# A change to a kernel

A Trainium2 kernel in raw Bass. Each change is traced through the code before it is run; then its result is given, and at the end why.

## The inputs

From the reference program:

~~~python
D_MODEL = 2048
BATCH = 1
SEQ = 128
DEPTH = 2
DEC_BATCH = 1
DEC_SEQ = 256
PAST_LEN = 128
GRID_W = 64
HEAD_DIM = 128
A_Q_HEADS = 8
A_KV_HEADS = 2
B_HEADS = 8
A_WIDTH = A_Q_HEADS * HEAD_DIM
A_KV_WIDTH = A_KV_HEADS * HEAD_DIM
B_WIDTH = B_HEADS * HEAD_DIM
L0_WIDTH = A_WIDTH + B_WIDTH
L0_IN = A_WIDTH + 2 * A_KV_WIDTH + 3 * B_WIDTH + L0_WIDTH
NA_WIN_H = 8
NA_WIN_W = 16
MLA_HEADS = 16
Q_LORA = 512
KV_LORA = 512
QK_NOPE = 128
QK_ROPE = 64
V_DIM = 128
L1_WIDTH = MLA_HEADS * V_DIM
L1_IN = Q_LORA + KV_LORA + QK_ROPE + L1_WIDTH
Q_BLOCK = 128
ROPE_THETA = 10000.0
EPS = 1e-6
NEG_INF = -1e30
kernel_name = 'hybrid_diffusion_prefix_step'
_drawn_inputs = setup_inputs
def setup_inputs(seed: int = 0) -> dict:
    key = jax.random.key(seed)
    ks = jax.random.split(key, 28)
    f32 = jnp.float32
    def nrm(k, shape, scale=1.0):
        return jax.random.normal(k, shape, f32) * scale
    def gain(k, n):
        return 1.0 + 0.05 * jax.random.normal(k, (n,), f32)
    D = D_MODEL
    return {
        'x_prompt': nrm(ks[0], (BATCH, SEQ, D)),
        'x_sample': nrm(ks[1], (DEC_BATCH, DEC_SEQ, D)),
        'cache_l0_a_k': nrm(ks[2], (DEC_BATCH, PAST_LEN, A_KV_HEADS, HEAD_DIM)),
        'cache_l0_a_v': nrm(ks[3], (DEC_BATCH, PAST_LEN, A_KV_HEADS, HEAD_DIM)),
        'cache_l0_b_k': nrm(ks[4], (DEC_BATCH, PAST_LEN, B_HEADS, HEAD_DIM)),
        'cache_l0_b_v': nrm(ks[5], (DEC_BATCH, PAST_LEN, B_HEADS, HEAD_DIM)),
        'cache_l1_ckv': nrm(ks[6], (DEC_BATCH, PAST_LEN, KV_LORA)),
        'cache_l1_krope': nrm(ks[7], (DEC_BATCH, PAST_LEN, QK_ROPE)),
        'c': nrm(ks[8], (DEC_BATCH, D)),
        'c_ctx': nrm(ks[9], (D,)),
        'l0_norm': gain(ks[10], D),
        'l0_ada_w': nrm(ks[11], (D, 3 * D), 0.5 * D ** -0.5),
        'l0_ada_b': nrm(ks[12], (3 * D,), 0.02),
        'l0_w_in': nrm(ks[13], (D, L0_IN), D ** -0.5),
        'l0_q_norm': gain(ks[14], HEAD_DIM),
        'l0_k_norm': gain(ks[15], HEAD_DIM),
        'l0_rpb': nrm(ks[16], (B_HEADS, 2 * NA_WIN_H - 1, 2 * NA_WIN_W - 1), 0.2),
        'l0_w_out': nrm(ks[17], (L0_WIDTH, D), L0_WIDTH ** -0.5),
        'l1_norm': gain(ks[18], D),
        'l1_ada_w': nrm(ks[19], (D, 3 * D), 0.5 * D ** -0.5),
        'l1_ada_b': nrm(ks[20], (3 * D,), 0.02),
        'l1_w_in': nrm(ks[21], (D, L1_IN), D ** -0.5),
        'l1_q_a_norm': gain(ks[22], Q_LORA),
        'l1_w_q_b': nrm(ks[23], (Q_LORA, MLA_HEADS * (QK_NOPE + QK_ROPE)), Q_LORA ** -0.5),
        'l1_kv_a_norm': gain(ks[24], KV_LORA),
        'l1_w_kv_b': nrm(ks[25], (KV_LORA, MLA_HEADS * (QK_NOPE + V_DIM)), KV_LORA ** -0.5),
        'l1_w_out': nrm(ks[26], (L1_WIDTH, D), L1_WIDTH ** -0.5),
        'final_norm': gain(ks[27], D),
    }
def setup_inputs(seed=0):
    import zlib
    import numpy as np
    out = dict(_drawn_inputs(seed))
    spreads = {}
    factors = {'cache_l0_a_k': 8.0,
     'cache_l0_a_v': 8.0,
     'cache_l0_b_k': 38.88,
     'cache_l0_b_v': 32.144,
     'cache_l1_ckv': 5.829,
     'cache_l1_krope': 8.0,
     'l0_q_norm': 8.0,
     'l0_rpb': 64.0,
     'l1_q_a_norm': 8.0,
     'l1_w_q_b': 2.676}
    for name, (base, spread) in spreads.items():
        noise = np.random.default_rng([zlib.crc32(name.encode()), seed]).standard_normal(out[name].shape)
        drawn = base * np.exp(spread * noise) if base else spread * noise
        out[name] = __import__('jax').numpy.asarray(drawn.astype(out[name].dtype))
    for name, factor in factors.items():
        out[name] = (out[name] * factor).astype(out[name].dtype)
    return out
~~~

## The kernel

This version passes the check below. Parts that the changes do not touch are left out, as marked.

~~~python
from contextlib import ExitStack
import numpy as np
import concourse.bass as bass
from concourse import mybir
F32 = mybir.dt.float32
F32R = mybir.dt.float32r
ALU = mybir.AluOpType
ACT = mybir.ActivationFunctionType
X = mybir.AxisListType.X
P = 128
D = 2048
KT = D // P
CH = 512
NT = 3
# ... lines 15 to 17 left out
GRID_W = 64
# ... lines 19 to 24 left out
SLOT = 1024
SPC = KT * CH // SLOT
KPS = SLOT // CH
RAW_RING, HI_RING, ADA_RING = 6, 3, 7
ADA_PAIRS = 5
# ... lines 30 to 36 stand in the diff
SC0 = HEAD ** -0.5
SC1 = (HEAD + ROPE) ** -0.5
GROUP = 4
LATENT = TOK - P
UNITS = GROUP * NT
# ... lines 42 to 45 left out
N_A, N_B, N_OUT, N_GATE, N_H = 2, 2, D // CH, D // CH, 4
EARLY = 12
LAST = 3
Y_CUT = D // 2
W_KV = 0
W_QA = W_KV + SPC
W_A = W_QA + SPC
W_B = W_A + N_A * 2 * SPC
W_O0 = W_B + (N_B * 4 - 1) * SPC
# ... lines 55 to 98 left out
RES_0, ROWS_0 = 1, 1
# ... lines 100 to 112 left out
def need(eng, sem, count):
    if count > 0:
        eng.wait_ge(sem, count)
# ... lines 116 to 122 left out
        self.before = Pair(index - 1) if index > 0 else None
# ... lines 124 to 135 left out
def build(nc, t_in, t_out):
    ctx = ExitStack()
    with ctx:
# ... lines 139 to 196 left out
        rows = sb("rows", [P, 6, CH])
# ... lines 198 to 230 left out
        gathered = sb("gathered", [P, 8])
        column = sb("column", [P, 33])
# ... lines 233 to 241 stand in the diff
        ada_flat = ada.rearrange("p r n -> p (r n)")
        ada_pair = [ada_flat[:, 2 * q * SLOT:2 * (q + 1) * SLOT] for q in range(3)]
# ... lines 244 to 251 left out
        AD = bank("ada_bank")
        S = [bank("scores0"), bank("scores1")]
        TB = bank("turned")
        OB = bank("attended")
        BX = [S[0], S[1], TB, OB]
        PAIR_BANKS = G + [AD]
        QUERY_BANKS = [G[0], G[1], AD, G[2]]
        QB = [S[0], S[1], OB]
# ... lines 260 to 268 left out
        v_in = [sem(f"v_in{i}") for i in range(V_RING)]; v_used = sem("v_used")
        gv_in = [sem(f"gv_in{i}") for i in range(V_RING)]; gv_used = sem("gv_used")
        column_set = sem("column_set"); summed = sem("summed")
        rows_free = sem("rows_free")
# ... lines 273 to 276 left out
        evac = sem("evac")
# ... lines 278 to 286 left out
        gate_done = sem("gate_done")
# ... lines 288 to 297 left out
        o_made = sem("o_made"); o_gated = sem("o_gated"); o_hi = sem("o_hi"); o_low = sem("o_low")
        grow_out = sem("grow_out"); gbc_in = sem("gbc_in"); res_in = sem("res_in")
        res_done = sem("res_done"); x1_out = sem("x1_out"); x1_last = [sem(f"x1_last{t}") for t in range(NT)]; y_left = sem("y_left"); y_right = sem("y_right"); gained = sem("gained")
        y_out = sem("y_out"); fn_in = sem("fn_in"); lc_in = sem("lc_in"); gain_in = sem("gain_in")
        x1_dram = nc.dram_tensor("x1_scratch", [P, NT, D], F32, kind="Internal").ap()
# ... lines 303 to 321 stand in the diff
        sums_at += [W_O0 + j for j in sorted(sums_in_out)]
        V_END = len(SUMS) * KT
# ... lines 324 to 358 left out
        def _(sp):
# ... lines 360 to 374 left out
            for e in range(1, SLICES):
                for half in range(2):
                    load_w(2 * e - 2 + half)
                    for q in range(2):
                        load_ada(SPC // 2 * e + 2 * half + q)
            load_w(W_A - 2)
            load_w(W_A - 1)
# ... lines 382 to 387 left out
            def load_spare():
                for n, place in enumerate(spare):
                    sp.dma_start(place, t_in["ada_all"][3 * HALVES + n]
# ... lines 391 to 398 stand in the diff
                at = 3 * HALVES + 2 * (KT - V_GATE + v % V_GATE) + v // V_GATE
                sp.dma_start(gate_ring[:, v % V_RING, :], t_in["ada_all"][at]).then_inc(gv_in[v % V_RING], 16)
            for w in range(W_A, W_A + 2):
                load_w(w)
            sp.wait_ge(ada_used, 2 * HALVES)
            in_order = list(visits)
            load_visit(visits[in_order[0]])
            for v in range(V_RING):
                load_sum(v)
            for w in range(W_A + 2, W_END):
                load_w(w)
                slot = w - RAW_RING
                if slot in in_order[:-1]:
                    load_visit(visits[in_order[in_order.index(slot) + 1]])
                for v in range(V_RING, V_END):
                    if sums_at[v - V_RING] == slot:
                        load_sum(v)
                if slot == W_O0 + 2 * SPC:
# ... lines 417 to 424 left out
            for t in range(NT):
# ... lines 426 to 430 left out
                sp.dma_start(out[:, Y_CUT:D], u[:, t, Y_CUT:D]).then_inc(y_out, 16)
            sp.wait_ge(y_out, 96)
        @block.tensor
        def _(pe):
# ... lines 435 to 467 left out
            def query_parts(w, m, n, bank_free):
                for at in range(SPC * HALF_BLOCKS * n // UNITS, SPC * HALF_BLOCKS * (n + 1) // UNITS):
# ... lines 470 to 473 left out
                    if k == 0 and b != 2:
                        pe.wait_ge(evac, m + min(b, NT - 1) + 1 - NT)
# ... lines 476 to 536 left out
            def ada_visit(slot):
                if slot not in visits:
                    return
                q = visits[slot]
                if q == 0:
                    need(pe, rows_free, ROWS_0)
                    need(pe, slice_copied, SLICES)
                for i in range(VISIT):
                    k, half = 2 * q + i // 2, i % 2
                    p = VISIT * q + i
                    landed(pe, p_in, p)
                    for gg in range(2):
# ... lines 549 to 560 stand in the diff
                if k == SHARED - 1:
                    last.then_inc(spare_used, 1)
            def add_partitions(bank_, half, sums):
                for gg in range(2):
                    g = 2 * half + gg
                    for v in range(2):
# ... lines 567 to 579 stand in the diff
                pe.wait_ge(x_free, X_QN)
                for half in range(2):
                    last = add_partitions(S[0], half, [[gate_acc[:, half, v, gg * CH:(gg + 1) * CH]
                                                        for gg in range(2)] for v in range(2)])
                last.then_inc(summed, 1)
            def ada_slice(e, visits):
                for v in visits:
                    if v == 0:
                        need(pe, slice_copied, e)
                    for half in range(2):
                        at = SPC * e + 2 * v + half
                        landed(pe, ada_in, at // 2)
                        slot = ada_pair[at // 2 % ADA_PAIRS][:, at % 2 * SLOT:(at % 2 + 1) * SLOT]
                        for kk in range(KPS):
                            k = 4 * v + 2 * half + kk
                            g = k % 4
                            last = pe.matmul(AD[32 * g:32 * g + 32, :], silu_c[:, k, :],
                                             slot[:, kk * CH:(kk + 1) * CH],
                                             start=(v == 0), stop=(v == 3), tile_position=(0, 32 * g))
                        last.then_inc(ada_used, 1)
            def gather_slice(e):
                need(pe, slice_copied, e + 1)
                need(pe, t_free, T_M + e)
                turn(TB, [rows[:, e % 2, b * P:(b + 1) * P] for b in range(4)]).then_inc(t_done, 1)
            def turn_tokens(k):
                if k >= len(QB):
                    before = k - len(QB)
# ... lines 607 to 632 left out
            def gate_slot(i, j):
# ... lines 634 to 636 left out
                for b in range(GROUP):
                    if j == 0:
                        pe.wait_ge(evac, M_G + i * GROUP + b - 3)
# ... lines 640 to 699 left out
            def first_chunks(e, c, tiles=range(NT)):
                if e == 0 and c == 1:
                    for half in range(2):
                        pe.wait_ge(x0_free[half], KT // 2)
# ... lines 704 to 719 left out
            for i in range(N_A):
# ... lines 721 to 741 left out
                for n in range(UNITS):
# ... lines 743 to 749 left out
                    for piece in (2 * n, 2 * n + 1) if i < N_A - 1 else ():
                        j = piece // NT
                        chunk_slot((W_A + SPC + j + i * (2 * SPC)), j, m + NT, tiles=[piece % NT])
                    if i == N_A - 1:
                        query_parts(W_A + SPC + i * (2 * SPC), m + NT, n, (rows_free, ROWS_0 + 1))
                    for j in beside(n):
                        ada_visit(W_A + SPC + j + i * (2 * SPC))
                attend_a(UNITS - 1)
            for i in range(N_B):
                w0, m = W_B + i * 4 * SPC, (M_B + i * M_B_PER)
                tau, n0 = (T_B + i * T_B_PER), (N_UB + i * UNITS)
                for j in range(3 * SPC):
                    if j == 3 * SPC - 1:
                        need(pe, t_free, tau + GROUP)
                        if i == N_B - 1:
                            pe.wait_ge(x_free, X_U0 + EARLY)
# ... lines 766 to 773 stand in the diff
                        need(pe, evac, m + NT)
                        pe.wait_ge(kc_in, 16 * (i + 1))
                        b = token_blocks(stage[1], h * P)
                        turn_in(tau + h, [b[0], kcache[:, h * P:(h + 1) * P], b[1], b[2]])
                    if i == N_B - 1 and early_u0(j):
# ... lines 779 to 787 left out
                for n in range(UNITS):
                    prob_turn(n0 + n, n % NT, tau + (GROUP + n))
                    if n + 2 < UNITS:
# ... lines 791 to 793 left out
                    if i == N_B - 1:
                        out_tile(X_U0, W_O0, M_O0, n)
                    else:
                        query_parts(w0 + 3 * SPC, m + (3 * NT), n, (evac, m))
                attend_b(UNITS - 1)
            finish_turned_chunk(X_U0, W_O0, M_O0, UNITS // NT, N_UH, T_H)
            for i in range(N_OUT - 1):
# ... lines 801 to 809 stand in the diff
            first_latent_chunk()
# ... lines 811 to 817 stand in the diff
                if k > 0:
                    pe.matmul(*low, start=False, stop=False)
                last = pe.matmul(AD[:, 0:TOK], kr_pair[:, k].rearrange("p s n -> p (s n)"), act_hi[:, k, :],
# ... lines 821 to 824 left out
            for i in range(N_GATE - 1):
                for j in range(SPC):
                    gate_slot(i, j)
                    if i == 0 and j == 0:
                        pe.wait_ge(evac, M_KR + 1)
# ... lines 830 to 836 stand in the diff
            for j in range(SPC):
                gate_slot(N_GATE - 1, j)
# ... lines 839 to 845 left out
            def rope_chunk(c):
# ... lines 847 to 849 left out
                for j in range(R_SLOTS):
# ... lines 851 to 853 left out
                    for t in range(NT):
                        if j == 0:
                            pe.wait_ge(evac, m + t + 1 - 4)
# ... lines 857 to 866 left out
            def turn_rope(index):
                c = index // 4
                pe.wait_ge(evac, M_R + (c + 1) * NT)
# ... lines 870 to 873 left out
            def pair_product(g, c):
# ... lines 875 to 880 left out
                pe.wait_ge(evac, g.m + c + 1 - 4)
# ... lines 882 to 949 left out
            def pair_attention(g, following):
                for t in range(NT):
# ... lines 952 to 960 left out
                    if following is None:
                        if t == 0:
                            pe.wait_ge(pair_low, PAIR_PRODUCTS * 2 * N_H - 1)
# ... lines 964 to 975 left out
                    if following is None:
                        if t == 0:
                            pe.wait_ge(pair_low, PAIR_PRODUCTS * 2 * N_H)
# ... lines 979 to 1003 left out
        def _(act):
# ... lines 1005 to 1039 left out
            def evacuate(m, w, outs, scale=1.0, banks=G):
                for t, out in enumerate(outs):
                    tile_done(m, w, t)
                    copy(out, banks[t][:], scale).then_inc(evac, 1)
            def copy_queries(m, w):
                for h in range(GROUP):
# ... lines 1046 to 1049 left out
                    copy(qT[:, h, :], QUERY_BANKS[h][:, 0:TOK]).then_inc(evac, 1)
            def evacuate_gate(m, w, col, tiles=range(NT), banks=G):
                for t in tiles:
                    tile_done(m, w, t)
                    copy(u[:, t, col:col + CH], banks[t][:], 0.5)
                    act.activation(stage[1][:, t, :], banks[t][:], ACT.Tanh, scale=0.5).then_inc(evac, 1)
# ... lines 1056 to 1074 left out
            def square_sums(rows_, sizes, at, width, before):
                for t, tile in enumerate(sizes):
                    if before + t > 0:
                        act.wait_ge(ss_ready, before + t)
# ... lines 1079 to 1088 left out
            def copy_slice(e):
                act.wait_ge(ada_used, SPC * (e + 1))
                need(act, t_done, T_M + e - 1)
                copy(rows[:, e % 2, :], AD[:]).then_inc(slice_copied, 1)
# ... lines 1093 to 1117 left out
            act.wait_ge(evac, NT)
# ... lines 1119 to 1122 left out
            for i in range(N_A):
                m, tau, n0 = (M_A + i * (2 * NT)), (T_A + i * T_A_PER), (N_UA + i * UNITS)
                for j in range(SPC):
# ... lines 1126 to 1133 left out
                    if j == 1:
# ... lines 1135 to 1138 left out
                        copy(k_group, v4[:, :, slice(i * HEAD, i * HEAD + HEAD)]).then_inc(group_copied, 1)
# ... lines 1140 to 1168 left out
            for i in range(N_B):
                m, tau = (M_B + i * M_B_PER), (T_B + i * T_B_PER)
                n0 = (N_UB + i * UNITS)
                for j in range(3 * SPC):
# ... lines 1173 to 1188 left out
                    if i == N_B - 1:
                        for k in early_u0(j):
                            turned_high(X_U0 + k, act_hi[:, k, :], TOK)
# ... lines 1192 to 1198 stand in the diff
                        evacuate_gate(m + (2 * NT), w_gate, i * CH + N_A * CH, [0, 1])
                    prob_copy(n0 + n, n % NT, tau + (GROUP + n))
                    if n + 2 < UNITS:
                        exponent(n0 + (n + 2), (n + 2) % NT, NEAR)
                    if n == 0:
                        evacuate_gate(m + (2 * NT), w_gate, i * CH + N_A * CH, [2])
                    for j in beside(n) if i < N_B - 1 else []:
# ... lines 1206 to 1209 left out
                    if i == N_B - 1 and n % NT == 1:
                        split_hi(W_O0 + 2 + n // NT)
            def chunk_squares(i, res, sums, tiles=range(NT)):
                cols = slice(i * CH, i * CH + CH)
# ... lines 1214 to 1245 left out
            act.wait_ge(v_used, V_END)
# ... lines 1247 to 1264 left out
            for c in range(2):
                for j in range(4 if c == 0 else 0, SPC):
                    if j == SPC - 1 and c == 0:
                        evacuate(M_QL, (W_QL + j), [stage[0][:, t, :] for t in range(NT)])
                    if j == SPC - 1 and c == 1:
                        act.wait_ge(vb_out, N_B * 16)
                        evacuate((M_QL + NT), (W_QL + SPC + j), [v4[:, kt, :] for kt in KEY_TILE])
                    split_hi(W_QL + c * SPC + j + 2)
            for t in range(NT):
                act.wait_ge(evac, M_QL + 1 + t)
# ... lines 1275 to 1277 left out
            copy(krot, AD[:, 0:TOK]).then_inc(evac, 1)
            split_hi(W_G + 1)
            for t in range(NT):
                act.wait_ge(evac, M_QL + NT + 1 + t)
                act.wait_ge(ss_ready, SS_LAT - 2 * NT + 1 + t)
                act.activation(stage[1][:, t, :], v4[:, KEY_TILE[t], :], ACT.Square,
                               accum_out=ss[:, NT + t:NT + t + 1]).then_inc(ss_ready, 1)
            for i in range(N_GATE):
# ... lines 1286 to 1292 stand in the diff
                            turned_high(X_CKV + j - 4, ckv_hi[:, j - 4, :], KEYS)
                    split_hi(W_G + i * SPC + j + 2)
                act.wait_ge(gate_done, (N_A + N_B) * NT + i * GROUP)
# ... lines 1296 to 1298 left out
                for b in range(GROUP):
# ... lines 1300 to 1306 left out
                    act.activation(gate_tanh[:, b, :], PAIR_BANKS[b][:, 0:TOK], ACT.Tanh, scale=0.5)\
                        .then_inc(evac, 1)
            turned_high(X_KR, kr_hi[:], KEYS)
            act.wait_ge(gate_done, (N_A + N_B) * NT + N_GATE * GROUP)
# ... lines 1311 to 1317 left out
            def rope_high(index):
                act.wait_ge(x_done, X_R + (index if index < 6 else 7) + 1)
                for h in range(2):
                    high, _, half = stack_halves(index, h)
                    copy(high, bank_of(X_R + index)[half, 0:TOK]).then_inc(rope_hi, 1)
            def pair_out(g, c):
# ... lines 1324 to 1330 left out
                if c < 2:
                    copy(qT[:, h + c, 0:P], bank_[:, 0:P], SC1)
                    copy(q_hi[:, h + c, P:TOK], bank_[:, P:TOK], SC1).then_inc(evac, 1)
                elif c < 4:
                    copy(kT[:, h + c - 2, 0:P], bank_[:, 0:P])
                    copy(k_hi[:, h + c - 2, P:KEYS], bank_[:, P:KEYS]).then_inc(evac, 1)
                elif c == 4:
                    copy(v4[:, 0, h * P:(h + 2) * P], bank_[:, 0:2 * P])
                    copy(v_hi[:, 1, h * P:(h + 2) * P], bank_[:, 2 * P:4 * P]).then_inc(evac, 1)
                else:
                    copy(v_hi[:, 2:4, h * P:(h + 2) * P],
                         bank_[:].rearrange("p (t d) -> p t d", t=2)).then_inc(evac, 1)
# ... lines 1343 to 1353 left out
            def turned_p_high(g, n):
                if n < 4:
                    need(act, o_made, 4 * (g.index - 1) + 3 + n % 2)
                if g.index == N_H and n == 2:
                    act.wait_ge(o_low, 2 * N_H)
# ... lines 1359 to 1364 left out
            def pair_attention(g, following):
                for t in range(NT):
# ... lines 1367 to 1373 left out
                    after, m = (g, n + 2) if t < NT - 1 else (following, 0)
# ... lines 1375 to 1405 left out
            def scale_left(t):
                act.wait_ge(rstd_ready, POW_Y + t + 1)
                act.wait_ge(gained, (N_OUT - 1) * NT)
                part = u[:, t, 0:Y_CUT]
                copy(part, part, rstd[:, t:t + 1]).then_inc(y_left, 1)
# ... lines 1411 to 1421 left out
        def _(dve):
# ... lines 1423 to 1461 left out
            def modulation(first, third, gain):
                for which in range(2):
                    x = first + which
                    dve.wait_ge(x_done, x + 1)
                    for v in range(2):
                        part = BX[x % 4][:].rearrange("p (j g q) -> p q g j", j=4, g=4)[:, v]
# ... lines 1468 to 1480 left out
            def modulation_slice(e):
                need(dve, t_done, T_M + e + 1)
                at = slice(KPS * e, KPS * (e + 1))
# ... lines 1484 to 1493 left out
            def add_rows(third_at, used, count):
                dve.wait_ge(used, count)
                dve.wait_ge(rows_in, 8 * 16)
                rows_at = rows[:, third_at, :]
                dve.tensor_tensor(rows_at, AD[:], rows_at, ALU.add).then_inc(rows_free, 1)
            def add_sums(third_at, part, bank_, count):
# ... lines 1500 to 1507 stand in the diff
                    return dve.tensor_scalar(out, slot, scalar, None, ALU.mult)
# ... lines 1509 to 1525 stand in the diff
                half, k = at // V_GATE, at % V_GATE
                landed(dve, gv_in, at)
                need(dve, gv_used, at)
                for v in range(2):
                    acc = gate_acc[:, half, v, :]
                    last = add_product(acc, gate_ring[:, at % V_RING, :], KT - V_GATE + k, v,
# ... lines 1532 to 1544 left out
            def token_sum(t, squares):
# ... lines 1546 to 1549 left out
                dve.tensor_scalar(ms[:, t:t + 1], total, 1.0 / D, EPS, ALU.mult, ALU.add).then_inc(ms_ready, 1)
            def last_residual(t, m, w_end):
# ... lines 1552 to 1555 left out
                dve.tensor_tensor(stage[0][:, t, :], G[t][:], gate_bc[:, min(t, 1), D - CH:D], ALU.mult)\
                    .then_inc(evac, 1)
                dve.wait_ge(evac, m + t + 1)
# ... lines 1559 to 1619 left out
            def finish_gate(m, gates, col, tiles=range(NT)):
                for t in tiles:
                    need(dve, evac, m + t + 1)
                    at = u[:, t, col:col + CH]
                    dve.scalar_tensor_tensor(out=at, in0=stage[1][:, t, :], scalar=1.0, in1=at,
                                             op0=ALU.add, op1=ALU.mult).then_inc(gate_done, 1)
                need(dve, gate_done, gates + tiles[-1] + 1)
            def finish_turned_gate(i):
                for b in range(GROUP):
                    at = gated[:, i * GROUP + b, :]
                    dve.wait_ge(evac, M_G + i * GROUP + b + 1)
                    dve.scalar_tensor_tensor(out=at, in0=gate_tanh[:, b, :], scalar=1.0, in1=at,
                                             op0=ALU.add, op1=ALU.mult).then_inc(gate_done, 1)
                dve.wait_ge(gate_done, (N_A + N_B) * NT + (i + 1) * GROUP)
# ... lines 1634 to 1639 left out
            def finish_turned_chunk(x, xh, w, first):
                split_lo(w + first + 2)
                for k in range(EARLY, KT):
# ... lines 1643 to 1648 stand in the diff
                own.add(dve.tensor_scalar(gain_q[:], gain_q[:], SC0, None, ALU.mult))
                for t in range(NT):
# ... lines 1651 to 1708 left out
            for half in range(2):
                dve.wait_ge(x0_free[half], KT // 2)
# ... lines 1711 to 1721 left out
            for i in range(N_A):
                m, tau, n0 = (M_A + i * (2 * NT)), (T_A + i * T_A_PER), (N_UA + i * UNITS)
                for j in range(SPC):
# ... lines 1725 to 1760 left out
                    if j in sums_in_a:
                        for v in range(2):
                            part_product(i * SPC + sums_in_a[j], v)
                for n in range(UNITS):
                    if n + 2 < UNITS:
# ... lines 1766 to 1770 left out
                    for j in beside(n):
                        split_lo(W_A + SPC + j + 2 + i * (2 * SPC))
                    part_product(i * SPC + 2 + n // 2, n % 2)
                output(n0 + (UNITS - 1), NT - 1, i * CH + (GROUP - 1) * P)
                if i == 0:
                    add_rows(2, p_used, P_END)
            for i in range(N_B):
                m, tau = (M_B + i * M_B_PER), (T_B + i * T_B_PER)
                n0, col = (N_UB + i * UNITS), (N_A + i) * CH
                if i == 0:
                    dve.wait_ge(o_done, n0)
# ... lines 1782 to 1789 stand in the diff
                        maximum(n0 + 1, 1, 0, True)
                    split_lo(W_B + i * 4 * SPC + j + 2)
                    if j in sums_in_b[i]:
                        for v in range(2):
                            part_product(sums_in_b[i][j], v)
                    if i == N_B - 1:
                        for k in early_u0(j):
                            low_block(X_U0, XH_U0, k)
                for n in range(UNITS):
                    if n + 2 < UNITS:
                        maximum(n0 + (n + 2), (n + 2) % NT, (n + 2) // NT, True)
                    if 1 <= n <= NT:
                        finish_gate(m + (2 * NT), ((N_A + i) * NT), col, [n - 1])
                    if n > 0:
                        output(n0 + (n - 1), (n - 1) % NT, col + (n - 1) // NT * P)
                    for j in beside(n) if i < N_B - 1 else []:
                        split_lo(W_B + (i * 4 + 3) * SPC + j + 2)
                    if i == 0 and n in sums_in_units:
                        part_product(sums_in_units[n], n % 2)
                    if i == N_B - 1 and n % NT == 2:
# ... lines 1810 to 1816 stand in the diff
            dve.wait_ge(res_in, 32)
            residual(0)
            for i in range(1, N_OUT - 1):
                for j in range(SPC):
                    split_lo(W_O0 + i * SPC + j + 2)
                    if SPC * i + j in sums_in_out:
                        for v in range(2):
                            part_product(sums_in_out[SPC * i + j], v)
                dve.wait_ge(evac, M_O0 + (i + 1) * NT)
                dve.wait_ge(res_in, 32 * (i + 1))
                residual(i * CH)
# ... lines 1828 to 1834 stand in the diff
            def trunk_sum(t):
                token_sum(t, SS_OUT0 + (N_OUT - 1) * NT)
# ... lines 1837 to 1841 left out
            first, rest = slice(0, D - CH), slice(D - CH, D)
# ... lines 1843 to 1916 left out
            for i in range(N_GATE - 1):
                for j in range(3 if i == 0 else 0, SPC):
# ... lines 1919 to 1925 stand in the diff
                if j < 4:
                    turned_low(X_QN + j, qn_hi[:, j, :], qn_lo[:, j, :], TOK, XH_QN + j)
# ... lines 1928 to 1932 left out
            def rope_low(index):
                for h in range(2):
                    high, low, half = stack_halves(index, h)
                    dve.wait_ge(rope_hi, 2 * index + h + 1)
                    last = dve.tensor_tensor(low, bank_of(X_R + index)[half, 0:TOK], high.bitcast(F32),
                                             ALU.subtract)
                last.then_inc(x_free, 1)
            for c in range(2):
                split_lo(W_R + c * R_SLOTS + 2)
                for t in range(1, NT):
                    dve.wait_ge(evac, M_R + c * NT + t + 1)
# ... lines 1944 to 1951 left out
            def pair_lower(g, c):
                at, bank_ = 2 * g.parity + c % 2, pair_bank(g.index, c)
                dve.wait_ge(evac, g.m + c + 1)
# ... lines 1955 to 1969 left out
            def scale(g, n):
                at = g.n + n
                part = prob[:, at % 3, 0:P if n < 2 else 3 * P]
# ... lines 1973 to 1975 left out
                dve.tensor_scalar(part, part, rinv[:, at % 4:at % 4 + 1], None, ALU.mult).then_inc(p_scaled, 1)
# ... lines 1977 to 1990 left out
            def out_low(g, h):
                head = 2 * g.index + h
                dve.wait_ge(o_hi, head + 1)
                dve.tensor_tensor(act_lo[:, head, :], gated[:, head, :], act_hi[:, head, :].bitcast(F32),
                                  ALU.subtract).then_inc(o_low, 1)
            def pair_attention(g, following):
                for t in range(NT):
# ... lines 1998 to 2018 left out
                    after, m = (g, n + 2) if t < NT - 1 else (following, 0)
# ... lines 2020 to 2057 left out
            dve.wait_ge(evac, M_O1 + NT)
# ... lines 2059 to 2081 left out
            def scale_middle(t):
                dve.wait_ge(rstd_ready, POW_Y + t + 1)
                part = u[:, t, Y_CUT:D - CH]
                dve.tensor_scalar(part, part, rstd[:, t:t + 1], None, ALU.mult).then_inc(y_right, 1)
            def scale_last(t):
                part = u[:, t, D - CH:D]
                dve.scalar_tensor_tensor(out=part, in0=part, scalar=rstd[:, t:t + 1], in1=fnorm[:, D - CH:D],
                                         op0=ALU.mult, op1=ALU.mult).then_inc(y_right, 1)
            for i in range(1, N_OUT - 1):
# ... lines 2091 to 2095 left out
                dve.wait_ge(evac, M_O1 + (i + 1) * NT)
# ... lines 2097 to 2119 left out
        def _(pool):
            def power(at, width):
                need(pool, ms_ready, at + 1)
                part = slice(0, width)
                pool.tensor_tensor(rstd[:, part], ms[:, part], mhalf[:, part], ALU.pow).then_inc(rstd_ready, 1)
# ... lines 2125 to 2132 left out
            pool.memset(rows[:, 2:6, :], 0.0).then_inc(rows_zero, 1)
# ... lines 2134 to 2154 left out
            for g in range(4):
# ... lines 2156 to 2158 left out
                pool.dma_start(rows[group, 3:6, :], bass.AP(b1.tensor, b1.offset + g * CH,
                                                            [[0, 2], [D, 3], [1, CH]])).then_inc(rows_in, 16)
# ... lines 2161 to 2168 left out
            for i in range(N_B):
                m, n0 = (M_B + i * M_B_PER), (N_UB + i * UNITS)
# ... lines 2171 to 2176 left out
                pool.dma_start(kcache[:], kc[:, slice(i * CH, i * CH + CH)]).then_inc(kc_in, 16)
                pool.dma_start(v4[:, 1, :], vc[:, slice(i * CH, i * CH + CH)]).then_inc(vc_in, 16)
# ... lines 2179 to 2183 left out
                    .then_inc(bias_ready, 1)
                need(pool, evac, m + NT)
# ... lines 2186 to 2193 stand in the diff
                pool.wait_ge(grow_out, 32 * (layer + 1))
# ... lines 2195 to 2201 stand in the diff
                pool.dma_start(stage[1][:, 0, :], t_in["x_prompt"][0][:, cols]).then_inc(res_in, 16)
                pool.dma_start(stage[1][:, 1:3, :],
# ... lines 2204 to 2214 left out
            pool.wait_ge(vb_out, N_B * 16)
            pool.dma_start(v4[:, 1, :], t_in["cache_l1_ckv"][0]).then_inc(lc_in, 16)
            pool.dma_start(krows[:, 1, 0, :], t_in["cache_l1_krope"][0]).then_inc(lc_in, 16)
            power(POW_LAT, 2 * NT)
# ... lines 2219 to 2225 stand in the diff
                pool.dma_start(stage[1], x1_dram[:, :, slice(i * CH, i * CH + CH)]).then_inc(res_in, 16)
            for t in range(NT):
                token_power(POW_Y, t)
            pool.wait_ge(side_out, 64)
            pool.wait_ge(kb_out, N_B * 16)
            pool.wait_ge(vb_out, N_B * 16)
# ... lines 2232 to 2235 left out
SS_OUT0 = (1 + 1 + N_A) * NT
SS_LAT = SS_OUT0 + N_OUT * NT + 2 * NT
def token_order():
    column, row = np.meshgrid(np.arange(GRID_W), np.arange(4), indexing="ij")
    token = row * GRID_W + column
    return np.concatenate([token[GRID_W // 2 - 1::-1].reshape(-1), token[GRID_W // 2:].reshape(-1)])
def slots(w, columns):
    out = []
    for c in columns:
        part = w[:, c:c + CH].reshape(KT // KPS, KPS, P, CH)
        out.append(part.transpose(0, 2, 1, 3).reshape(KT // KPS, P, SLOT))
    return out
def lay_out(x):
# ... lines 2249 to 2275 left out
    rows = np.stack([f["l0_ada_w"], f["l1_ada_w"]]).reshape(2, KT, P, 3, 2, SLOT)\
# ... lines 2277 to 2329 left out
~~~

## The check

Each version is built for the chip and then run in the instruction-level simulator with its race detector on. The run must end, and the outputs must be finite and agree with the reference within bounds. A version can fail by a data race, a semaphore race, a deadlock, NaN or inf, wrong values, a read of memory that it has not written, or a refusal by the build. The simulator fills memory that was never written with NaN and refuses most reads of bytes that still belong to an earlier tile. The race detector takes semaphore waits and drains, with what follows from them, as order. Queue order serves between TensorE's matmuls and transposes, except in the row-tile case below; on another engine it does not order a compute instruction's write after an earlier compute instruction's read, whatever the distance. It also counts as data races, when nothing orders them, two engines on one PSUM bank and 32-partition quadrant, reads included; two matmuls from different row tiles of one tiling mode into one bank and quadrant; and two Pool instructions in which different Q7 cores both read or both write the same 16 partitions, the cores being counted from each operand's start partition. A wait on an engine's compute instruction covers its earlier compute instructions. Most reads of SBUF or PSUM bytes last written under another tensor's name are refused, padding included.

## Change 1, to the kernel above

~~~diff
--- before.py
+++ after.py
@@ -30,7 +30,8 @@
 V_RING, P_RING = 3, 4
 SHARED = 2
 V_GATE = KT - SHARED
-SUMS = [(4, 0), (4, 1), (3, 0), (3, 1)]
+SUMS = [(4, 0), None, (4, 1), (3, 0), (3, 1)]
+VISITED = KT // 2
 SLICES = KT // KPS
 HALVES = 2 * KT
 EPS = 1e-6
@@ -233,9 +234,10 @@
         late_acc = sb("late_acc", [P, 2, CH], F32, at=late_at)
         bias_acc = sb("bias_acc", [P, 2, 2, CH], F32, at=bias_at)
         halves = ada.rearrange("p r (g n) -> p r g n", g=2)
-        early_of = [[rows[:, 0:2, :], u[:, 0:2, D - CH:D]], [halves[:, 0], halves[:, 1]],
-                    [halves[:, 2], halves[:, 3]], [halves[:, 2], halves[:, 3]]]
-        sums_of = early_of[:2] + [[rows[:, 0:2, :], late_acc[:]], [bias_acc[:, 0], bias_acc[:, 1]]]
+        gate_of = [[halves[:, 0], halves[:, 1]], [halves[:, 2], halves[:, 3]]]
+        scale_of = [[rows[:, 0:2, :], u[:, 0:2, D - CH:D]], [halves[:, 0], halves[:, 1]]]
+        early_shift = [halves[:, 2], halves[:, 3]]
+        shift_of = [[rows[:, 0:2, :], late_acc[:]], [bias_acc[:, 0], bias_acc[:, 1]]]
         spare_k = sb("spare_k", [P, 2, 2, CH], F32, at=kT_at)
         spare_q = sb("spare_q", [P, 2, CH], F32, at=qT_at)
         spare = [spare_k[:, 0], spare_k[:, 1], spare_q[:], v4[:, 2:4, :]]
@@ -303,19 +305,16 @@
         gate_dram = nc.dram_tensor("gate_scratch", [2, 2, D], F32, kind="Internal").ap()
         block = ctx.enter_context(nc.Block())
         VISIT = 4
-        visits = {W_A + 2 * q + 1: q for q in range(SPC)}
-        P_END = 2 * KT
+        visits = {W_A + 2 * q + 1: q for q in range(VISITED // 2)}
+        P_END = 2 * VISITED
         sums_in_a = {5: 0, 6: 1}
-        sums_in_b = [{j: KT + n for n, j in enumerate(j for j in range(2, 23) if j % 4 != 1)},
-                     {j: 2 * KT + 4 + n
-                      for n, j in enumerate((2, 3, 4, 5, 6, 7, 8, 9, 11, 13, 15, 16, 18, 19, 20, 22))}]
-        sums_in_units = {n: 2 * KT + (n - 2) // 2 for n in range(2, 10)}
-        sums_in_out = {SPC * i + j: 3 * KT + 4 + 6 * (i - 1) + n
-                       for i, places in ((1, (0, 1, 2, 4, 5, 6)), (2, (0, 1, 2, 4, 5)))
-                       for n, j in enumerate(places)}
-        sums_in_out = {at: v + 1 for at, v in sums_in_out.items()}
-        sums_in_out[UNITS // NT] = 3 * KT + 4
-        V_MOVED = [None, None, 3 * KT - 2, 3 * KT + 4]
+        sums_in_b = [{j: KT + n for n, j in enumerate(j for j in range(23) if j != 16)},
+                     {j: 2 * KT + 10 + n for n, j in enumerate(j for j in range(23) if j != 20)}]
+        sums_in_units = {n: 2 * KT + 6 + (n - 2) // 2 for n in range(2, 10)}
+        out_places = [SPC * i + j for i, places in ((0, range(UNITS // NT, SPC)), (1, (0, 1, 2, 4, 5, 6)),
+                                                    (2, (0, 1, 2, 4, 5, 6))) for j in places]
+        sums_in_out = {at: 4 * KT + n for n, at in enumerate(out_places)}
+        V_MOVED = 4 * KT - 2
         sums_at = [W_A + i * 2 * SPC + j for i in range(N_A) for j in (5, 6, 8, 9, 11, 12, 13, 15)]
         sums_at += [W_B + j for j in sums_in_b[0]] + [W_B + 3 * SPC + j for j in (2, 3, 5, 6)]
         sums_at += [W_B + 4 * SPC + j for j in sums_in_b[1]]
@@ -391,8 +390,12 @@
                                  .rearrange("p (g n) -> p g n", g=2)).then_inc(spare_in, 16)
             def load_sum(v):
                 need(sp, v_used, v + 1 - V_RING)
-                third, half = SUMS[v // KT]
-                at = (third - 2) * HALVES + 2 * (v % KT) + half
+                if SUMS[v // KT] is None:
+                    half, k = divmod(v % KT, KT - VISITED)
+                    at = 2 * (VISITED + k) + half
+                else:
+                    third, half = SUMS[v // KT]
+                    at = (third - 2) * HALVES + 2 * (v % KT) + half
                 sp.dma_start(v_ring[:, v % V_RING, :], t_in["ada_all"][at]).then_inc(v_in[v % V_RING], 16)
             def load_gate_sum(v):
                 need(sp, gv_used, v + 1 - V_RING)
@@ -549,12 +552,12 @@
                         g = 2 * half + gg
                         last = pe.matmul(AD[32 * g:32 * g + 32, :], silu_c[:, k, :],
                                          p_ring[:, p % P_RING, gg * CH:(gg + 1) * CH], start=(k == 0),
-                                         stop=(k == KT - 1), tile_position=(0, 32 * g))
+                                         stop=(k == VISITED - 1), tile_position=(0, 32 * g))
                     last.then_inc(p_used, 1)
             def spare_row(k):
                 pe.wait_ge(spare_in, 2 * SHARED * 16)
                 if k == 0:
-                    pe.wait_ge(rows_free, ROWS_0 + 3)
+                    pe.wait_ge(rows_free, ROWS_0 + 4)
                 for g in range(4):
                     last = pe.matmul(AD[32 * g:32 * g + 32, :], silu_c[:, k, :], spare[2 * k + g // 2][:, g % 2],
                                      start=(k == 0), stop=(k == SHARED - 1), tile_position=(0, 32 * g))
@@ -567,13 +570,12 @@
                         last = pe.matmul(bank_[32 * g:32 * g + 32, :], column[:, 1 - v:33 - v], sums[v][gg],
                                          start=(v == 0), stop=(v == 1), tile_position=(0, 32 * g))
                 return last
-            def third_sums(n):
+            def row_sums(sums_of, used, free):
                 pe.wait_ge(column_set, 1)
-                pe.wait_ge(v_used, 2 * KT * (n + 1))
-                need(pe, rows_free, ROWS_0 + 1 + n)
+                pe.wait_ge(v_used, used)
+                pe.wait_ge(rows_free, free)
                 for half in range(2):
-                    last = add_partitions(AD, half, [[a[:, gg, :] for gg in range(2)]
-                                                     for a in sums_of[2 * n + half]])
+                    last = add_partitions(AD, half, [[a[:, gg, :] for gg in range(2)] for a in sums_of[half]])
                 last.then_inc(summed, 1)
             def gate_sums():
                 pe.wait_ge(gv_used, 2 * V_GATE)
@@ -766,8 +768,12 @@
                         near_score(n0, 0, 0)
                         near_score(n0 + 1, 0, 1)
                     chunk_slot((w0 + j), j % SPC, m + (NT * (j // SPC)), depth=GROUP if j < SPC else NT)
-                    if i == 1 and j == 0:
-                        third_sums(0)
+                    if i == 0 and j == 16:
+                        pe.wait_ge(evac, m)
+                        row_sums(gate_of, 2 * KT, ROWS_0 + 1)
+                    if i == 1 and j == 6:
+                        pe.wait_ge(evac, m)
+                        row_sums(scale_of, 3 * KT, ROWS_0 + 2)
                     ada_visit(w0 + j)
                     if SPC + 1 <= j < SPC + 5:
                         h = j - SPC - 1
@@ -801,9 +807,9 @@
                 for j in range(SPC if i < N_OUT - 2 else SPC - LAST):
                     chunk_slot((W_O0 + SPC + j + i * SPC), j, (M_O0 + NT + i * NT))
                     if i == N_OUT - 2 and j == 0:
-                        third_sums(1)
+                        row_sums(shift_of, 5 * KT, ROWS_0 + 3)
                     if i == N_OUT - 2 and j == 2:
-                        pe.wait_ge(rows_free, ROWS_0 + 3)
+                        pe.wait_ge(rows_free, ROWS_0 + 4)
                         for which in range(2):
                             turn_out((X_MOD1 + which), [rows[:, 3 + which, b * P:(b + 1) * P] for b in range(4)])
             last_slots(W_QL, {SPC - 3: [0], SPC - 2: [1]})
@@ -811,7 +817,7 @@
             for j in range(SPC):
                 chunk_slot((W_QL + SPC + j), j, (M_QL + NT))
             w = W_KR
-            pe.wait_ge(rows_free, ROWS_0 + 4)
+            pe.wait_ge(rows_free, ROWS_0 + 5)
             need(pe, lo_ready, w + 1)
             for k in range(KT):
                 low = (AD[0:ROPE, 0:TOK], kr_pair[:, k, 0], act_lo[:, k, :])
@@ -830,7 +836,7 @@
                         turn_out(X_KROW, [krot[:, t * P:(t + 1) * P] for t in range(NT)])
                     if i == N_GATE - 2 and j == 6:
                         gate_sums()
-            pe.wait_ge(rows_free, ROWS_0 + 5)
+            pe.wait_ge(rows_free, ROWS_0 + 6)
             pe.wait_ge(qn_ready, N_A * NT + NT)
             pe.wait_ge(kvn_ready, 2)
             pe.wait_ge(lc_in, 32)
@@ -1192,7 +1198,7 @@
                 act.wait_ge(kb_out, 16 * (i + 1))
                 need(act, t_done, tau + GROUP)
                 if i == N_B - 1:
-                    act.wait_ge(rows_free, ROWS_0 + 2)
+                    act.wait_ge(rows_free, ROWS_0 + 3)
                 w_gate = w
                 for n in range(UNITS):
                     if n == 0:
@@ -1286,7 +1292,7 @@
                 for j in range(SPC if i < N_GATE - 1 else SPC - 1):
                     if i == N_GATE - 1:
                         if j == 0:
-                            act.wait_ge(rows_free, ROWS_0 + 5)
+                            act.wait_ge(rows_free, ROWS_0 + 6)
                         if j < 4:
                             turned_high(X_QN + j, qn_hi[:, j, :], TOK)
                         else:
@@ -1500,8 +1506,6 @@
                 dve.wait_ge(summed, count)
                 rows_at = rows[part, third_at, :]
                 dve.tensor_tensor(rows_at, bank_[part, :], rows_at, ALU.add).then_inc(rows_free, 1)
-            def add_third(n):
-                add_sums(SUMS[2 * n][0], slice(None), AD, n + 1)
             def add_product(out, slot, k, v, before):
                 scalar = silu_c[:, k, v:v + 1]
                 if before is None:
@@ -1509,17 +1513,25 @@
                 return dve.scalar_tensor_tensor(out=out, in0=slot, scalar=scalar, in1=before,
                                                 op0=ALU.mult, op1=ALU.add)
             def part_product(at, v):
-                part, k = at // KT, at % KT
+                part, k, row = at // KT, at % KT, at % KT
                 slot = v_ring[:, at % V_RING, :].rearrange("p (g n) -> p g n", g=2)
-                moved = V_MOVED[part]
-                out = sums_of[part][v] if moved is None or at >= moved else early_of[part][v]
-                before = early_of[part][v] if moved is None or at <= moved else out
+                if part == 1:
+                    half, k = divmod(k, KT - VISITED)
+                    row = VISITED + k
+                    before = out = gate_of[half][v]
+                elif part in (0, 2):
+                    before = out = scale_of[part // 2][v]
+                elif part == 3:
+                    out = early_shift[v] if at < V_MOVED else shift_of[0][v]
+                    before = early_shift[v] if at <= V_MOVED else out
+                else:
+                    before = out = shift_of[1][v]
                 if v == 0:
                     landed(dve, v_in, at)
                     need(dve, v_used, at)
-                    if at == V_MOVED[2]:
+                    if at == V_MOVED:
                         need(dve, t_done, T_B + T_B_PER + GROUP)
-                last = add_product(out, slot, k, v, None if k == 0 else before)
+                last = add_product(out, slot, row, v, None if k == 0 else before)
                 if v == 1:
                     last.then_inc(v_used, 1)
             def gate_product(at):
@@ -1643,6 +1655,8 @@
                     low_block(x, xh, k)
                 for j in range(first + 1, SPC):
                     split_lo(w + j + 2)
+                    for v in range(2):
+                        part_product(sums_in_out[j], v)
             def key_norms():
                 dve.wait_ge(ss_ready, 2 * NT)
                 dve.wait_ge(const_in, CONSTS * 16)
@@ -1782,8 +1796,10 @@
                     own.add(dve.memset(prob[:, :, NEAR:3 * P], 0.0))
                     own.sync()
                 for j in range(3 * SPC):
-                    if i == 1 and j == 1:
-                        add_third(0)
+                    if i == 0 and j == 17:
+                        add_sums(2, slice(None), AD, 1)
+                    if i == 1 and j == 8:
+                        add_sums(4, slice(None), AD, 2)
                     if j == 3 * SPC - 1:
                         dve.wait_ge(bias_ready, i + 1)
                         maximum(n0, 0, 0, True)
@@ -1810,7 +1826,7 @@
                         split_lo(W_O0 + 2 + n // NT)
                 output(n0 + (UNITS - 1), NT - 1, col + (GROUP - 1) * P)
             for v in range(2):
-                part_product(V_MOVED[3], v)
+                part_product(sums_in_out[UNITS // NT], v)
             finish_turned_chunk(X_U0, XH_U0, W_O0, UNITS // NT)
             dve.wait_ge(evac, M_O0 + NT)
             dve.wait_ge(gbc_in, 32)
@@ -1828,7 +1844,7 @@
             for j in range(SPC - 2):
                 split_lo(W_QL - SPC + j + 2)
                 if j == 1:
-                    add_third(1)
+                    add_sums(3, slice(None), AD, 3)
                 if j == 3:
                     modulation(X_MOD1, 3, 3)
             dve.wait_ge(res_in, 32 * N_OUT)
@@ -1919,7 +1935,7 @@
                     split_lo(W_G + j + 2 + i * SPC)
                     gate_products(W_G + j + i * SPC)
                     if i == N_GATE - 2 and j == 7:
-                        add_sums(5, slice(None), S[0], 3)
+                        add_sums(5, slice(None), S[0], 4)
                 finish_turned_gate(i)
             done = N_GATE - 1
             for j in range(SPC):
@@ -2186,8 +2202,8 @@
                 pool.dma_start(kb[:, slice(i * CH, i * CH + CH)], stage[1][:, 0, :]).then_inc(kb_out, 16)
                 need(pool, evac, m + 2 * NT)
                 pool.dma_start(vb[:, slice(i * CH, i * CH + CH)], v4[:, 0, :]).then_inc(vb_out, 16)
-            def gate_rows(layer, third, after):
-                pool.wait_ge(rows_free, ROWS_0 + 1 + 4 * layer)
+            def gate_rows(layer, third, free, after):
+                pool.wait_ge(rows_free, free)
                 for v in range(2):
                     pool.dma_start(gate_dram[layer, v].rearrange("(g n) -> g n", g=4),
                                    rows[v:v + 97:32, third, :]).then_inc(grow_out, 16)
@@ -2195,7 +2211,7 @@
                 pool.wait_ge(*after)
                 for v in range(2):
                     to_all(gate_bc[:, v, :], gate_dram[layer, v], gbc_in)
-            gate_rows(0, 2, (v_used, V_MOVED[3] + 1))
+            gate_rows(0, 2, ROWS_0 + 3, (v_used, V_MOVED + 1))
             for i in range(N_OUT):
                 need(pool, res_done, (RES_0 + i * NT))
                 cols = slice(i * CH, i * CH + CH)
@@ -2219,7 +2235,7 @@
             pool.wait_ge(kvn_ready, 2)
             pool.dma_start(t_out["ckv"][0], v4[:, 0, :]).then_inc(side_out, 16)
             pool.dma_start(t_out["krope"][0], krows[:, 0, 0, :]).then_inc(side_out, 16)
-            gate_rows(1, 5, (o_low, 2 * 2 * N_H))
+            gate_rows(1, 5, ROWS_0 + 6, (o_low, 2 * 2 * N_H))
             to_all(fnorm[:], t_in["final_norm"], fn_in)
             for i in range(N_OUT):
                 need(pool, res_done, (RES_0 + (N_OUT + i) * NT))
~~~

### Trace

1. The hunks in order.
 - `SUMS` gets a `None` part, and `VISITED = 8`.
 - `early_of`/`sums_of` become `gate_of`, `scale_of`, `early_shift`, `shift_of`, over the same rows, u, halves, `late_acc` and `bias_acc`.
 - `visits` has 4 entries and `P_END` is 16. The sum schedules are new, with `V_MOVED = 62`.
 - `load_sum` gets an index for the `None` part.
 - `ada_visit` stops at k = 7, and `spare_row` waits for `rows_free` 5.
 - `row_sums` replaces `third_sums`, at B0 j=16, B1 j=6 and output i=2 j=0, on bank AD.
 - The later `rows_free` thresholds rise by one, on PE, ACT and, for layer 1, Pool.
 - `part_product` is rewritten, and `finish_turned_chunk` takes three sums.
 - `add_sums` calls go to B0 j=17, B1 j=8 and output j=1; the S[0] call takes count 4.
 - `gate_rows` takes an explicit count, and layer 0 waits for `V_MOVED + 1`.

2. Does the schedule cover 80 products in order?
 - The A phase gives 0..15: slots 0,1, then units 2..7, and 8..15 for i=1.
 - B0 has 22 places, 16..37: j=0 takes 16, j=15 takes 31, j=17 takes 32, j=22 takes 37.
 - Units n=2..9 give 38..41 with v = n%2.
 - B1 gives 42..63: j=5 takes 47, j=19 takes 61, j=21 takes 62, j=22 takes 63.
 - `out_places` is 4..7, then 8,9,10,12,13,14, then 16,17,18,20,21,22, giving 64..79.
 - `V_END` = 80, and `sums_at` has 16+22+4+22+16 = 80 entries in rising order. The counts agree.

3. Is any weight row missed or doubled?
 - Four visits of four pieces give k=0..7 for both halves, and `p_used` 16 equals `P_END`. `start=(k == 0)` and `stop=(k == 7)` bracket the group.
 - For at=16, divmod(0, 8) = (0,0): row 8, load index 16. For at=24: half 1, row 8, index 17. For at=31: half 1, row 15, index 31.
 - `silu_c` uses `row`, while the overwrite test uses the reset `k`, so each half starts fresh. Part 2 loads 64+2k+1, third 4 half 1. Parts 3 and 4 load 2k and 2k+1 above 32. Complete.

4. Do SP's loads block? v=45 is issued at slot W_B+32 after `load_w` of W_B+38, and needs `v_used` 43, the product at DVE B1 j=0. That step needs weights only to W_B+34. v=67 comes at W_O0+4 and needs product 64, whose slice was issued at W_B+51. v=79 is issued at W_O0+18. Every wait looks backwards.

5. Bank AD at B0 j=16. PE waits for `evac` m, `v_used` 32 (DVE j=15) and `rows_free` 2, made by `add_rows(2, ...)` after A0. `QUERY_BANKS[2]` is AD, and `evac` m lies after the earlier chunk's copies, as far as the printed count arithmetic shows. DVE j=17 waits for `summed` 1 and makes `rows_free` 3.

6. Can the B0 units overwrite AD while DVE still reads it? There `query_parts` gates b=2 only by `(evac, m)`, already met. But at j=17 `add_sums` precedes `split_lo` of slot W_B+19, and PE needs `lo_ready` for that slot before it reaches the units. That wait covers the earlier DVE instruction, so the suspicion closes without a `rows_free` wait.

7. Halves 0 and 1 are overwritten by at=32 at DVE j=17, after `summed` 1, so PE has read the gate sums. Halves 2 and 3 are first overwritten by at=48 at B1 j=6, later still. At the start of part 1, `add_rows` had waited for all `p_used`, so reads of the visit ring are behind it if that ring shares these bytes (its lines are left out).

8. B1: PE j=6 waits for `v_used` 48 (DVE j=5), `rows_free` 3 and `evac` m, which covers the four query copies of the previous units. DVE j=8 waits for `summed` 2 and makes 4. DVE j=6 and 7 need nothing beyond PE's chunk progress, so no cycle. ACT writes u columns 1536..2047 through `evacuate_gate` only after `rows_free` 4, which follows PE's read of `scale_of[0][1]`.

9. The move at 62: `out` is rows 0:2 and `late_acc`, `before` is `early_shift`. DVE has passed `summed` 2, so PE's read of rows 0:2 is over. The `t_done` wait is met by the turns at j=9..12. `need(dve, v_used, at)` orders each accumulator read after the previous write; the Trainium skill warns that VectorE's DRAIN does not make that safe, and the semaphore does. at=63 takes both operands from `shift_of[0]`.

10. Part 4 first writes `bias_acc` at at=64, after the last B output. The former move into the same bytes stood at the same program place, with its preceding `v_used` also made at B1 j=22, so neither the write's place nor its semaphore cover moved. k=0 overwrites, so no unwritten byte is read.

11. When may `gate_bc` be filled? Its address is left out. The old `V_MOVED[3] + 1` matches it lying over halves 0..3: two rows of 2048 floats are four slots. Readers now are PE on `scale_of[1]` (before `rows_free` 4, waited) and at=62 on `early_shift` (before `v_used` 63, waited). The fill can now start during B1 instead of after it; if the bytes were attention buffers this would matter, but nothing printed says so. Gate row 2 is final at `rows_free` 3, below 4.

12. Tail: DVE product 79 is at i=2 j=6, after `split_lo` of W_O0+24. PE's chunk of that slot precedes `row_sums`, which waits for `v_used` 80 and `rows_free` 4. DVE adds at j=1 after splitting W_O0+27, making 5; PE j=2 and `spare_row` wait for 5. The spare add makes 6, gate sums from S[0] with `summed` 4 make 7, and every consumer says `ROWS_0 + 5` or `+ 6`. ACT's `v_used` V_END wait stands at top level, and its splits through W_O0+25 are left out; nothing printed places the wait before them.

13. `finish_turned_chunk` runs j=5..7 with products 65..67; at=64 precedes it. Only the X_U0 call is printed. AD matmuls stay K=128 at tile rows 0, so no row-tile clash. Legality and space are unchanged, since all names are views.

14. No printed line yields a race, cycle or wrong index. The riskiest access is the `query_parts` write of AD in the B0 units against DVE's j=17 read, closed by the `lo_ready` wait of slot W_B+19. Next is the early fill of `gate_bc`, closed by `rows_free` 4 and `v_used` 63. The forecast is that the version passes.

Verdict before the run: it passes the check (chance of passing: 83 in 100).

### Result

The version failed with a data race.

~~~text
RaceCondition: Single-core race (core 0)
WRITE(st_69) without proper synchronization with prior op WRITE(st_69) that updates res_in to 16, but this WRITE only waited on res_in >= 0. The prior op is SDMA packets on SWDGE queue 0 (qPoolDynamic) engines 0,1,2,3,4,5,6,7,8,9,10,11,12,13,14,15 (#33 on engine 0).
Prior Instruction I-13482 :  PL DMACopy wait:S[res_done]>=1 out=[dt.float32@st_69_set+1536:[[3072, 128], [1, 512]]] in=[dt.float32@in_x_prompt_set:[[2048, 128], [1, 512]]] queue=qPoolDynamic mode=Copy oob_is_err=True cce_op=AluOpType.bypass single_packet=False ant_dge_precooked=False  update:S[res_in]+=16
Current Instruction I-9444 : ACT Activation out=[dt.float32@st_69_set+1536:[[3072, 128], [1, 512]]] in=[dt.float32@gemm0_set:[[512, 128], [1, 512]], 0, 0.5, 0] func=ActivationFunctionType.Tanh  update:S[evac]++1
~~~

## Trying a fix

The prior write is Pool's residual load into `stage[1][:, 0, :]` (offset 1536), which waited for `res_done` 1; the current one is ACT's `Tanh` in `evacuate_gate`, likely B1's, t=0, into the same bytes. That first `need` is met early, so the load relied on `gate_rows` before it. The old count `V_MOVED[3] + 1` = 53 was made after B1's last `output`, behind every `finish_gate`. The change's `(v_used, V_MOVED + 1)` = 63 comes from product 62 at B1 j=21, before the units write and read `stage[1]`. Pool needs a DVE count made after those units. Product 64 stands exactly where 52 stood, so `v_used` 65 restores the old order. A `gate_done` wait before the load would leave the `gate_bc` fill early; 65 holds both back.

~~~diff
--- before.py
+++ after.py
@@ -2212,5 +2212,5 @@
                 for v in range(2):
                     to_all(gate_bc[:, v, :], gate_dram[layer, v], gbc_in)
-            gate_rows(0, 2, ROWS_0 + 3, (v_used, V_MOVED + 1))
+            gate_rows(0, 2, ROWS_0 + 3, (v_used, sums_in_out[UNITS // NT] + 1))
             for i in range(N_OUT):
                 need(pool, res_done, (RES_0 + i * NT))
~~~

`sums_in_out[UNITS // NT]` is 64, so Pool waits for 65, made behind B1's `finish_gate` calls and last `output`; each `finish_gate` waited for ACT's `evac`, which orders the `Tanh` first. Product 64 needs only `v_in` and earlier `v_used`, no Pool residual, so no cycle arises. The remaining risk is a second fault hidden by the first, in the moved sums or left-out address aliases; the restored place makes that moderate. Chance of passing: 82 in 100.

The patched version passed the check.

The pass confirms that the later count removes the reported race; the patched version was not run on a chip. It adds more order than this race needs: the `gate_bc` fill gives up its early start during B1 and waits for product 64 too. A `gate_done` wait of 12 between `gate_rows(0, ...)` and the residual loop would hold only what follows it, but no printed run tested it. The try's demand for a count made after the units is stricter than this race needs: by the printed lines, `gate_done` reaches 12 at B1's last `finish_gate`, in unit n=3. Whether the early `gate_bc` fill was itself safe is not shown, since its address is left out and the patch holds the fill back. The message does not name the group of the `Tanh`; B0's is ordered before product 62 through `finish_gate`, which leaves B1's among the printed calls.

## Why change 1 failed

Two engines' writes to the same bytes need an order that follows from semaphore waits or drains; the check states this rule. Before the change, the `gate_rows` wait gave that order to everything behind it on Pool's queue. The Trainium skill's overview also calls unsynced concurrent access to the same memory a real hazard, so a chip could lose residual or gate data (not run).

The trace in hindsight. Step 11 went wrong. It recomputed the new threshold and even said "The fill can now start during B1 instead of after it", but asked only about `gate_bc`. It assumed that the `after` count guarded that buffer alone. Pool is one instruction stream, so what stands behind `gate_rows` could move earlier with it, starting with the `res_in` loads. The printed `evacuate_gate` and `finish_gate` show who still uses `stage[1]` in the B1 units, and step 2, which holds here, already had product 62 at j=21. Step 14 then ranked the `gate_bc` fill among the riskiest accesses and closed it, without reaching the next Pool instructions. Its sentence that no printed line yields a race is false, and so is its forecast.

To carry over. When a change makes a semaphore threshold on a queue be met earlier, check every later instruction on that queue that relied on the old moment, and not only the access named beside the wait.
